# A change to a kernel

A Trainium2 kernel in raw Bass. Each change is traced through the code before it is run; then its result is given, and at the end why.

## The inputs

From the reference program:

~~~python
D_MODEL = 1024
BATCH = 1
SEQ = 512
DEPTH = 1
MEM_LEN = 256
CONV_CH = D_MODEL
CONV_K = 31
DIFF_HEADS = D_MODEL // 128
DIFF_HEAD_DIM = 64
DIFF_V_DIM = 2 * DIFF_HEAD_DIM
DIFF_WIDTH = DIFF_HEADS * DIFF_V_DIM
X_HEADS = 4
X_HEAD_DIM = D_MODEL // X_HEADS
X_WIDTH = X_HEADS * X_HEAD_DIM
N_BRANCH = 3
Q_BLOCK = 128
IN_SIZES = (
    2 * CONV_CH,
    CONV_CH,
    DIFF_WIDTH,
    DIFF_WIDTH,
    DIFF_WIDTH,
    DIFF_WIDTH,
    X_WIDTH,
    X_WIDTH,
    N_BRANCH * D_MODEL,
)
IN_COLS = sum(IN_SIZES)
IN_SPLITS = tuple(int(c) for c in np.cumsum(IN_SIZES)[:-1])
MIX_A = D_MODEL // 2
MIX_B = D_MODEL - MIX_A
CHUNK = 128
A_GROUPS = 4
A_GROUP_DIM = MIX_A // A_GROUPS
B_HEAD_DIM = 64
B_HEADS = MIX_B // B_HEAD_DIM
LORA_W = 64
LORA_A = 64
LORA_G = 160
RWKV_COLS = 3 * MIX_B + LORA_W + LORA_A + LORA_G
IN_COLS_2 = 2 * MIX_A + RWKV_COLS
FFN_HIDDEN = ((8 * D_MODEL + 3 * 256 - 1) // (3 * 256)) * 256
ALPHA = (2 * DEPTH) ** 0.25
LN_EPS = 1e-5
def setup_inputs(seed=0):
    out = dict(first_inputs(seed))
    for name, value in second_inputs(seed + 1).items():
        if name != "x":
            out[name + "_2"] = value
    return out
def setup_inputs(seed=0):
    import zlib
    import numpy as np
    out = dict(_drawn_inputs(seed))
    spreads = {}
    factors = {'mem_norm_g': 8.0,
     'conv_dw_b': 7.106,
     'conv_ln_g': 5.176,
     'conv_ln_b': 31.511,
     'diff_qn_g': 4.538,
     'diff_kn_g': 4.833,
     'lambda_q1': 3.237,
     'lambda_q2': 200.0,
     'diff_subln_g': 4.407,
     'x_qn_g': 8.0,
     'x_kn_g': 8.0,
     'emb_ln_b_2': 2.793,
     'b_ada_2': 4.839,
     'sg_ln_g_2': 29.589,
     'sg_ln_b_2': 64.0,
     'b_s_2': 7.138,
     'w_up_2': 8.0,
     'a0_2': 8.0,
     'a_up_2': 3.065,
     'k_k_2': 182.474,
     'k_a_2': 8.0,
     'r_k_2': 3.428,
     'lnx_g_2': 28.423,
     'lnx_b_2': 64.0,
     'ln1_b_2': 2.82,
     'ln2_b_2': 2.905}
    for name, (base, spread) in spreads.items():
        noise = np.random.default_rng([zlib.crc32(name.encode()), seed]).standard_normal(out[name].shape)
        drawn = base * np.exp(spread * noise) if base else spread * noise
        out[name] = __import__('jax').numpy.asarray(drawn.astype(out[name].dtype))
    for name, factor in factors.items():
        out[name] = (out[name] * factor).astype(out[name].dtype)
    return out
~~~

## The kernel

This version passes the check below. Parts that the changes do not touch are left out, as marked.

~~~python
import itertools
import math
import numpy as np
import concourse.bass as bass
from concourse import mybir
FP32 = mybir.dt.float32
FP32R = mybir.dt.float32r
ACT = mybir.ActivationFunctionType
ALU = mybir.AluOpType
AX = mybir.AxisListType.X
P = 128
D = 1024
S = 512
M = 256
KT = D // P
TT = S // P
# ... lines 17 to 20 left out
HALF = 64
# ... lines 22 to 24 left out
MIX = D // 2
FW = MIX // P
# ... lines 27 to 29 left out
CHUNK = 64
NC = S // CHUNK
UNIT = 1024
OFFSET = 64
MASKED = -1e30
LOG2_SHIFT = 20
LN_EXP = "natural_log_exp_and_others"
# ... lines 37 to 46 stand in the diff
SUM_OF = {"T2": "S2", "T3": "S3", "T1": "S1", "B22": "S4"}
AHEAD = 4
GATES_AT = 17
ROW_SPOT = {"emb": "even", "ln1": "odd", "ln2": "even", "sg": "sg"}
Y_AT_STEP = {8: (0, 1), 9: (2,), 10: (3,), 11: (4,), 12: (5,), 13: (6,)}
COLUMN_VECTORS = [
    ("norm_g", D), ("mem_norm_g", D), ("conv_dw_b", D), ("conv_ln_g", D), ("conv_ln_b", D),
    ("diff_qn_g", HALF), ("diff_kn_g", HALF), ("diff_subln_g", P), ("x_qn_g", X_DIM), ("x_kn_g", X_DIM),
    ("emb_ln_g_2", D), ("emb_ln_b_2", D), ("mu_shift_2", 1824), ("w0_2", MIX), ("a0_2", MIX),
# ... lines 56 to 76 left out
        for pair in range(KT // 2):
# ... lines 78 to 92 left out
        for half, pair in KEY_PAIRS.get(n, ()):
# ... lines 94 to 148 left out
    def up(self, *key):
        self.count += self.step
        if self.counting:
            assert key not in self.value, key
            self.value[key] = self.count
        assert self.value[key] == self.count, key
        return self.sem, self.step
    def at(self, *key):
        return self.sem, self.value.get(key, 1) if self.counting else self.value[key]
# ... lines 158 to 162 left out
    def up(self):
        self.count += 1
        return self.sem, 1
# ... lines 166 to 172 left out
    def take(self, engine, signal, *key):
        if self.free is not None:
            engine.wait_ge(*self.free[0].at(*self.free[1]))
        self.free = (signal, key)
        return self.ap
# ... lines 178 to 180 left out
    def take(self, engine, use, signal, *key):
        place = self.places[self.uses % len(self.places)]
        self.uses += 1
        assert self.of.get(use, place.ap) is place.ap, use
        self.of[use] = place.ap
        return place.take(engine, signal, *key)
# ... lines 187 to 195 left out
class Map:
    def __init__(self, nc, at, end):
        self.nc, self.at, self.end = nc, at, end
    def __call__(self, name, shape, dtype=FP32):
        size = 4 * math.prod(shape[1:])
        size = -(-size // 32) * 32
        assert self.at + size <= self.end, (name, self.at + size - self.end)
        got = self.nc.alloc_sbuf_tensor_at(name, shape, dtype, offset=self.at)
        self.at += size
        return got
    def pair(self, name, shape):
        return self(name + "_hi", shape, FP32R), self(name + "_lo", shape, FP32R)
def view(t):
    return t.bitcast(FP32)
def interleave(*tasks):
    tasks = list(tasks)
    while tasks:
        for task in list(tasks):
            if next(task, tasks) is tasks:
                tasks.remove(task)
def build(nc, dram, out):
# ... lines 217 to 231 left out
    def chain(name):
        chains.append(Chain(nc.alloc_semaphore(name)))
        return chains[-1]
# ... lines 235 to 247 left out
    here = Map(nc, parts_at + OFFSET, usable.at)
    half_weights = [here.pair(f"half_weight{n}", [P, UNIT]) for n in range(SPLIT)]
    scratch = [usable(f"scratch{n}", [P, S]) for n in range(8)]
# ... lines 251 to 258 left out
    Y_AT = usable.at
    H_AT = Y_AT + 16384 + OFFSET
    B_AT = H_AT + 32768
    M_AT = B_AT + 32768
    END = nc.sbuf_usable_end
    here = Map(nc, Y_AT, H_AT)
    y_T = here("y_T", [P, KT, S])
    assert parts_at % 512 == H_AT % 512
    here = Map(nc, H_AT, B_AT)
    h_T = here.pair("h_T", [P, KT, S])
    here = Map(nc, B_AT, M_AT)
# ... lines 270 to 272 left out
    here = Map(nc, B_AT, M_AT)
# ... lines 274 to 279 left out
    here = Map(nc, cross_at, END)
    u_pad = [here(f"conv_in{n}", [P, PAD + S]) for n in range(2)]
    here = Map(nc, cross_at, END)
# ... lines 283 to 289 left out
    here = Map(nc, mem_at, kx_at)
    junk = here("junk", [P, D])
    here = Map(nc, mem_at, kx_at)
    q_x = [here.pair(f"q_x{n}", [P, 2, S]) for n in range(2)]
    here = Map(nc, kx_at, vx_at)
    x_in = [here(f"x_in{t}", [P, D]) for t in range(TT)]
    here = Map(nc, vx_at, END)
    mem_in = [here(f"mem_in{t}", [P, D]) for t in range(MT)]
    here = Map(nc, cross_at, END)
# ... lines 299 to 307 left out
    here = Map(nc, qd_at, END)
    late_gates = [here(f"late_gate{n}", [P, S]) for n in range(4)]
    second = Map(nc, M_AT, END)
    x_rows = [second(f"x_rows{t}", [P, D]) for t in range(TT)]
    const_at = second.at
    lora_in = second("lora_in", [P, S])
    gd_T = second("gd_T", [P, 2, S])
    lora_w = second("lora_w", [P, MIX])
    g_up = second("g_up", [P, 2, MIX])
    keep = second("keep", [P, S])
    mask = second("mask", [P, 2 * CHUNK])
# ... lines 319 to 332 stand in the diff
    here = Map(nc, B_AT, M_AT)
    h2_T = here.pair("h2_T", [P, KT, S])
    here = Map(nc, Y_AT + OFFSET, H_AT)
    y_a = here.pair("y_a", [P, FW, S])
    here = Map(nc, H_AT, B_AT)
    AR = here("AR", [P, FW, 2, S])
# ... lines 339 to 355 stand in the diff
    here, there = Map(nc, Y_AT, H_AT), Map(nc, B_AT, M_AT)
    early_parts = {label: (here if n < 2 else there).pair(f"early_weight{n}", [P, UNIT]) for n, label in enumerate(EARLY)}
    here = Map(nc, H_AT, B_AT)
    h3_T = here.pair("h3_T", [P, KT, S])
    here = Map(nc, const_at, END)
# ... lines 361 to 368 left out
    here = Map(nc, B_AT, M_AT)
# ... lines 370 to 372 left out
    here = Map(nc, Y_AT + OFFSET, H_AT)
# ... lines 374 to 379 left out
    here = Map(nc, B_AT + 16384, M_AT)
    h3_full = here("h3_full", [P, KT, S])
    here = Map(nc, Y_AT, H_AT)
    full_sums = {name: here(f"full_sum_{name}", [P, KT // 2, M]) for name in ("S1", "S2", "S3")}
    full_sums["S4"] = full_sums["S1"]
    here = Map(nc, H_AT, B_AT)
    last_squares = here("last_squares", [P, D])
    there = Map(nc, sums_at, sums_end)
    hidden_hi_of = [there(f"hidden_hi{n}", [P, S], FP32R) for n in range(16)]
    hidden_hi_of += [here(f"hidden_hi{n}", [P, S], FP32R) for n in range(16, FT)]
    banks = [nc.alloc_psum_tensor(f"bank{n}", [P, 512], FP32) for n in range(8)]
    bank_places = [Place(bank[:, :]) for bank in banks]
    def bank_ring(numbers):
# ... lines 393 to 399 stand in the diff
    conv_places, silu_ring = ring([bank[:, :] for bank in banks[4:6]]), ring([bank[:, :] for bank in (banks[7], banks[5])])
    wide = bank_ring((0, 1, 2, 4, 5, 6, 7))
    seven_places = {part: bank_ring((n,)) for part, n in (("B11", 0), ("T2", 1), ("T3", 2), ("T1", 4), ("T4", 5))}
    whole_places = {"ffn_g": bank_ring((3,)), "ffn_u": bank_ring((6,))}
    gate_places = bank_ring((7,))
    half_places, last_places = bank_ring((0, 1, 2, 3)), bank_ring((3, 4, 5, 6, 7, 0, 1, 2))
    places = [Place(t[:, :]) for t in (*scratch, *more)]
    def place_ring(numbers, extra=()):
        rings.append(Ring([places[n] for n in numbers] + [Place(t[:, :]) for t in extra]))
        return rings[-1]
    conv_gate_ring, sq_ring, conv_r_ring = place_ring((0, 1)), place_ring((2, 3, 4, 6, 7)), place_ring((5,))
    norm_ring, norm_ring_q = place_ring((8, 9)), place_ring((8, 9))
    x_gate_ring, p_ring, merge_ring = place_ring((0, 1, 2, 3)), place_ring((4, 5, 6, 7)), place_ring((8, 9, 10, 0, 1))
    norm_ring_d, d_gate_ring, o_ring = place_ring((0, 1)), place_ring((2, 3)), place_ring((4,))
    last_merge_ring = place_ring((0, 1), late_gates)
# ... lines 415 to 423 stand in the diff
    for n in range(SPLIT):
        slot = half_weights[n]
        half_slots += [tuple(t[:, half * S:(half + 1) * S] for t in slot) for half in range(2)]
    half_slots.append(tuple(t[:, :] for t in last_part))
    f_logw, f_wall, f_total, s_sq = scratch[0], scratch[3], scratch[5], scratch[4:6]
    gate_tiles = {2: scratch[0:2], 5: scratch[5:7]}
    def column(name, n=0):
        at = COLUMN_AT[name] + n
# ... lines 432 to 442 left out
    class Mix:
        def __init__(self, part):
            self.part = part
        def __getitem__(self, key):
            lanes, k, tokens = key
# ... lines 448 to 505 left out
    sg_mixed, sg_out, ya_hi, ya_lo = signal("sg_mixed"), signal("sg_out"), signal("ya_hi"), signal("ya_lo")
    shift_own, shift_done, lora_ready = signal("rwkv_own_token"), signal("rwkv_shifted"), signal("lora_ready")
    pe_f, act_f, dve_f = signal("feature_pe"), signal("feature_act"), signal("feature_dve")
# ... lines 509 to 524 left out
    def mm3(pe, o, lhs, rhs, start, stop, onto=False):
        pe.matmul(o, lhs[0], rhs[0], start=start, stop=False, skip_group_check=onto)
        pe.matmul(o, lhs[0], rhs[1], start=False, stop=False, skip_group_check=onto)
        return pe.matmul(o, lhs[1], rhs[0], start=False, stop=stop, skip_group_check=onto)
    def activate(act, o, i, func, bias=0.0, scale=1.0, accum=None):
        if func in (ACT.Exp, ACT.Ln) and table[0] != LN_EXP:
            act.preload_act_table_set(LN_EXP)
            table[0] = LN_EXP
        elif func not in (ACT.Exp, ACT.Ln, ACT.Copy, ACT.Square, ACT.Identity):
            table[0] = func
        if accum is None:
            return act.activation(o, i, func, bias=bias, scale=scale)
        return act.activation(o, i, func, bias=bias, scale=scale, accum_out=accum)
# ... lines 538 to 549 left out
    def feed_hi(act, count=1):
        for _ in range(count):
# ... lines 552 to 559 left out
            elif plan[u][0] == EARLY[2]:
                act.wait_ge(*yb_lo.at(FW - 1))
# ... lines 562 to 568 left out
        return weight_lo_pool.at(u) if u in by_pool else weight_lo.at(u)
# ... lines 570 to 732 left out
    def feature_unit(pe, label, bank, rhs, width=S, mid=None, ready=None, mid_at=KT // 2):
# ... lines 734 to 744 left out
    def first_units(pe, what, labels, rhs):
# ... lines 746 to 748 left out
        def products(g, features):
            tokens = turned_columns(g)
# ... lines 751 to 819 left out
        for pair in range(KT // 2):
            pe_turn_pair(pe, what, tiles, g, pair)
    def pe_first_unit(pe, label):
        bank, (hi, lo) = unit_bank(pe, label), parts[turn_of[index[label]]]
        def products(g, k):
            tokens = turned_columns(g)
# ... lines 826 to 828 left out
        for pair in range(KT // 2):
# ... lines 830 to 866 left out
        bank = square_places.take(pe, "conv_sq", conv_r) if g == 0 else square_places["conv_sq"]
# ... lines 868 to 890 left out
        for half, pair in KEY_PAIRS.get(n, ()):
# ... lines 892 to 912 left out
        bank = side.take(pe, ("xs", h, t), expd, "x", h, t)
# ... lines 914 to 920 left out
        bank = side.take(pe, ("xt", h, t), p_lo, "x", h, t)
# ... lines 922 to 926 left out
        bank = side.take(pe, ("xo", h, c), o_gated, "x", h, c)
# ... lines 928 to 1000 left out
        bank = side.take(pe, ("dt", h, t), p_lo, "d", h, t)
# ... lines 1002 to 1006 left out
        bank = side.take(pe, ("do", h), o_normed, h)
# ... lines 1008 to 1015 left out
        bank = stats.take(pe, ("do", h), o_r, h)
# ... lines 1017 to 1019 left out
        bank = stats.take(pe, (what, h), norm_r, what, h)
# ... lines 1021 to 1093 left out
    def pe_second_in(pe):
# ... lines 1095 to 1097 left out
        out_banks = []
        for pair in range(KT // 2):
            token_unit(pe, ("pv", 0), pair, out_banks, h2_T, lambda t: side.take(pe, ("pv", t), sg_gelu, t))
        head = head_features(lambda f: pe_features(pe, f), lambda f: pe_tokens(pe, f))
        for i, n in enumerate(SHIFT_ORDER):
# ... lines 1103 to 1109 stand in the diff
                for g in range(4):
# ... lines 1111 to 1123 stand in the diff
        bank = feature_banks(f).take(pe, ("a", f), act_f, f, "a")
        pe.matmul(bank, lora_w[HALF:P, cols], lora_in[HALF:P, :], start=True, stop=True).then_inc(*pe_f.up(f, "a"))
        yield
        bank = stats.take(pe, ("kk", f), dve_f, f, "clamped")
        pe.wait_ge(*act_f.at(f, "sq"))
        pe.matmul(bank, ones_head[:, :], f_sq[f][:, :], start=True, stop=True).then_inc(*pe_f.up(f, "kk"))
# ... lines 1130 to 1132 left out
        yield
        yield
        yield
    def pe_tokens(pe, f):
        bank = stats.take(pe, ("bonus", f), dve_f, f, "bonus")
# ... lines 1138 to 1144 stand in the diff
                pe.wait_ge(*shift_done.at(8 + f))
            for i in range(TT):
                done = pe.transpose(bank[:, cut(i)], source[:, cut(i)], ident[:, :])
            done.then_inc(*pe_f.up(f, "tok", n))
            if n % 2:
                yield
    def pe_square(pe, bank, lhs, rhs, m, rows, lanes):
        return pe.matmul(bank[lanes, cut(m, CHUNK)], lhs(m, rows), rhs(m, rows), start=True, stop=True)
    def pe_squares(pe, bank, lhs, rhs, crossed=False, turned=False):
# ... lines 1154 to 1157 left out
    def pe_level(pe, banks, Y, V, table, crossed):
        for m in range(8):
            for part in range(2):
                rows = cut(part ^ crossed, CHUNK)
# ... lines 1162 to 1175 left out
    def pe_chunks(pe, f):
        LM0, LM1, X, Y, V, AL = work[f % 2]
        K_tok, V_tok = tokens[f % 2]
        table, masked, rows_of, identity = chunk_parts(f)
        pe.wait_ge(*dve_f.at(f, "K"))
        def matrices(source):
            pair = [wide.take(pe, ("LM", f, source, j), dve_c, f, "masked", source, j) for j in range(2)]
            for n in range(TT):
# ... lines 1184 to 1190 stand in the diff
        matrices(0)
        yield
        for level in range(6):
            bank = wide.take(pe, ("V", f, level), dve_c, f, "V", level)
            if level == 0:
# ... lines 1196 to 1219 left out
            pe.wait_ge(*act_f.at(f, "tok", 3))
# ... lines 1221 to 1226 left out
        pair = [wide.take(pe, ("GH", f, half), (act_c, dve_c)[half], f, "GH", half) for half in range(2)]
# ... lines 1228 to 1238 left out
        pair = [wide.take(pe, ("QP", f, part), dve_c, f, "Q", part) for part in range(2)]
        pe.wait_ge(*act_c.at(f, "GH", 0))
        pe.wait_ge(*dve_c.at(f, "GH", 1))
        for n in range(TT):
            for j in range(2):
                for part in range(2):
                    m, lanes, heads = TT * j + n, cut(part, CHUNK), head_rows(j)
# ... lines 1246 to 1249 left out
        pair = [wide.take(pe, ("ZY", f, part), act_c, f, "y0", part) for part in range(2)]
        for first, second in (("BH", "KV"), ("HR", "VR")):
            for n in range(TT):
                for name in (first, second):
                    for j in range(2):
                        for part in range(2):
                            m, lanes, heads = TT * j + n, cut(part, CHUNK), head_rows(j)
# ... lines 1257 to 1270 left out
    def pe_states(pe, f):
        P_T, Z = chunk_state[f % 2]
        Q_f, y0 = AR[:, f, 1, :], k_T[:, f, :]
        for c in range(1, NC - 1):
# ... lines 1275 to 1280 left out
            for j in range(2):
                heads = head_rows(j)
# ... lines 1283 to 1285 left out
        bank = state_banks(f).take(pe, ("later", f), dve_s, f, "later")
        pe.wait_ge(*dve_s.at(f, "state", NC - 2))
        pe.wait_ge(*dve_c.at(f, "Q", 1))
        for c in range(1, NC):
            for j in range(2):
                heads = head_rows(j)
# ... lines 1292 to 1294 left out
        bank = state_banks(f).take(pe, ("mean", f), dve_s, f, "centred")
        pe.wait_ge(*dve_s.at(f, "later"))
        pe.matmul(bank, ones_head[:, :], y0, start=True, stop=True).then_inc(*pe_s.up(f, "mean"))
        yield
        bank = state_banks(f).take(pe, ("var", f), act_s, f, "r")
        pe.wait_ge(*act_s.at(f, "sq"))
# ... lines 1301 to 1306 stand in the diff
        yield
    def shift_target(n):
        if n < 12:
# ... lines 1310 to 1321 stand in the diff
    def pe_rwkv(pe):
        pe.wait_ge(*masks_ready.at())
        pe.wait_ge(*ident_ready.at(1))
        rwkv_rounds(lambda f: pe_features(pe, f), lambda f: pe_tokens(pe, f), lambda f: pe_chunks(pe, f),
                    lambda f: pe_states(pe, f), lambda: pe_out_steps(pe), lambda v: pe_gate_rows(pe, v))
# ... lines 1327 to 1334 left out
    def pe_out_steps(pe):
        pe.wait_ge(*ya_lo.at(TT - 1))
        for pair in range(KT // 2 - 1):
# ... lines 1338 to 1341 left out
    def pe_second_out(pe):
        pe.wait_ge(*yb_lo.at(FW - 1))
# ... lines 1344 to 1361 left out
    def pe_sevens(pe, n):
        blocks = {"B11": (0, firsts), "T4": (KT // 2, lasts), "B21": (KT // 2, firsts)}
        def moving(part, k):
            if part in SUM_OF:
                return tuple(t[:, k, :] for t in sums[SUM_OF[part]])
            at, tokens = blocks[part]
            return tuple(t[:, at + k, tokens] for t in h3_T)
        def product_of(part, bank, start=True):
# ... lines 1370 to 1426 left out
    def act_root(act, o, i, log, scale, bias, got):
        activate(act, log, i, ACT.Ln, bias=bias, scale=scale).then_inc(*act_own.up())
        act.wait_ge(*act_own.last())
        activate(act, o, log, ACT.Exp, scale=-0.5).then_inc(*got)
    def act_square_rows(act, what, t, source, loaded):
        act.wait_ge(*loaded.at())
        activate(act, junk[:, :], source[:, :], ACT.Square, accum=spot(what, "sq", t)).then_inc(*act_own.up())
# ... lines 1434 to 1437 left out
    def act_turned(act, what, hi, gain, g, k):
        act.wait_ge(*turned.at(what, g, turned_last(what, k)))
        activate(act, hi[:, k, turned_columns(g)], turned_bank(what, g, k), ACT.Copy, scale=column(gain, k)).then_inc(
            *turned_hi.up(what, g, k))
    def act_take(act, label, o, func):
        act.wait_ge(*product.at(*label))
        activate(act, o, units[label], func).then_inc(*taken["act"].up(*label))
    def act_norm_root(act, what, h, bank, o, size, width=S):
        act.wait_ge(*norm_sum.at(what, h))
        act_root(act, o[:, 0:width], bank[:, 0:width], o[:, 0:width], 1.0 / size, EPS6, norm_r.up(what, h))
    def act_branch_hi(act, name, n, source, step):
        act.wait_ge(*step)
        act.activation(branch[0][:, n, :], source, ACT.Copy).then_inc(*branch_hi.up(name, n))
    def act_program(act):
# ... lines 1452 to 1463 left out
        for n in range(KT - 1):
# ... lines 1465 to 1481 left out
            if n == 0:
# ... lines 1483 to 1485 left out
                activate(act, silu_row[:, :], silu_row[:, :], ACT.Silu).then_inc(*silu_row_ready.up())
# ... lines 1487 to 1499 left out
    def act_key_squares(act, half):
        for t in range(MT):
            o = norm_ring.take(act, ("xk", half, t), key_turned, 2 * half + 1)
            act.wait_ge(*product.at("xk", half, "tile", t))
            for m in range(2):
                activate(act, o[:, cut(m, X_DIM)], key_places["xk", half, t][:, cut(m, X_DIM)], ACT.Square,
                         accum=spot("xk", half, "sq", n=4)[:, 2 * t + m:2 * t + m + 1]).then_inc(*act_own.up())
# ... lines 1507 to 1659 left out
    def act_differential(act):
# ... lines 1661 to 1667 left out
        def turns(h, t):
# ... lines 1669 to 1671 left out
            act.activation(a_T[0][:, 0:t + 1, cut(t)], grid(side["dt", h, t][:, 0:(t + 1) * P]), ACT.Copy).then_inc(
# ... lines 1673 to 1682 left out
        def o_square(h):
            o = o_ring.take(act, h, o_gated, "d", h)
            act.wait_ge(*value.at("d", h))
            act.activation(o, side["do", h], ACT.Square).then_inc(*o_sq.up(h))
# ... lines 1687 to 1694 left out
        activate(act, lam[:, 2:4], lam[:, 0:2], ACT.Exp).then_inc(*lam_exp.up())
        for h in range(HEADS):
# ... lines 1697 to 1731 left out
            if h in DV_AT:
                half = DV_AT[h]
                feed_hi(act, KT // 2)
                for t in range(TT):
# ... lines 1736 to 1738 left out
                    act.activation(v_d[0][:, t, :], side["dv", half, t], ACT.Copy).then_inc(*v_hi.up("d", half, t))
# ... lines 1740 to 1788 left out
    def act_modulated(act, what, hi, n, g, features):
# ... lines 1790 to 1792 left out
        for k in features:
            gain, shift = fold[:, 2 * n, k:k + 1], fold[:, 2 * n + 1, k:k + 1]
            if k % 2 and what == "ln1":
                activate(act, hi[:, k, turned_columns(g)], turned_bank(what, g, k), ACT.Identity, bias=shift, scale=gain).then_inc(
# ... lines 1797 to 1802 left out
            activate(act, modulated_full(what, g, k), turned_bank(what, g, k), ACT.Identity, bias=shift, scale=gain).then_inc(
# ... lines 1804 to 1825 left out
    def act_second_in(act):
# ... lines 1827 to 1835 left out
        for t in range(TT):
            v = sg_ring.take(act, t, sg_lo, t)
            act.wait_ge(*product.at("pv", 0, "tile", t))
            activate(act, v, side["pv", t], ACT.Gelu_apprx_tanh).then_inc(*sg_gelu.up(t))
        head = head_features(lambda f: act_features(act, f), lambda f: act_tokens(act, f))
        for i, n in enumerate(SHIFT_ORDER):
            feed_hi(act)
            act.wait_ge(*product.at("rwkv", n))
            activate(act, shift_target(n), units["rwkv", n], ACT.Copy, scale=spot("one_minus_mu", n=15)[:, n:n + 1]).then_inc(
                *shift_own.up(n))
            if i < TT:
                act_row_root(act, "sg", i, EPS5)
                if i:
                    act.wait_ge(*sg_mixed.at(i - 1))
                act.wait_ge(*sg_out.at(i, "shifted"))
                act.activation(v_sg[0][:, :], sg_ring[i], ACT.Copy).then_inc(*sg_hi.up(i))
            if 4 <= i < 4 + TT:
# ... lines 1853 to 1862 stand in the diff
        act.wait_ge(*pe_f.at(f, "w"))
        if f:
            act.wait_ge(*dve_f.at(f - 1, "A"))
        activate(act, f_logw[:, :], feature_banks(f)["w", f], ACT.Sigmoid, bias=column("w0_2", f)).then_inc(*act_f.up(f, "log_w"))
        act.wait_ge(*pe_f.at(f, "a"))
        activate(act, f_a[f][:, :], feature_banks(f)["a", f], ACT.Sigmoid, bias=column("a0_2", f)).then_inc(*act_f.up(f, "a"))
        act.wait_ge(*shift_done.at(4 + f))
        if f == 2:
            act.wait_ge(*pe_f.at(0, "bonus"))
        act.activation(f_sq[f][:, :], k_T[:, f, :], ACT.Square, scale=column("k_k_2", f)).then_inc(*act_f.up(f, "sq"))
        yield
        act.wait_ge(*dve_f.at(f, "before"))
        activate(act, f_logw[:, :], f_logw[:, :], ACT.Exp).then_inc(*act_f.up(f, "w_before"))
        yield
        act.wait_ge(*dve_f.at(f, "clamped"))
        activate(act, f_sq[f][:, :], f_sq[f][:, :], ACT.Ln, scale=2.0 ** LOG2_SHIFT).then_inc(*act_own.up())
        act.wait_ge(*act_own.last())
        activate(act, f_sq[f][:, :], f_sq[f][:, :], ACT.Exp, bias=SHIFT, scale=-0.5).then_inc(*act_f.up(f, "kk_r"))
        yield
        if f:
            act.wait_ge(*dve_f.at(f - 1, "ke"))
        activate(act, f_wall[:, :], f_total[:, :], ACT.Exp).then_inc(*act_f.up(f, "w_all"))
        yield
        act.wait_ge(*dve_f.at(f, "last_w"))
        activate(act, f_wall[:, :], f_total[:, :], ACT.Exp, scale=-1.0).then_inc(*act_f.up(f, "inverse"))
        yield
        act.wait_ge(*dve_f.at(f, "to_end"))
        activate(act, f_wall[:, :], f_wall[:, :], ACT.Exp).then_inc(*act_f.up(f, "end"))
        yield
        yield
    def act_tokens(act, f):
        LM0, AL = work[f % 2][0], work[f % 2][5]
        by_head = "p (n j c) -> p n j c"
        for n in range(4):
# ... lines 1897 to 1903 stand in the diff
                o, bank = LM0[:, :, :, 2 * CHUNK:3 * CHUNK].rearrange("p j n c -> p n j c"), bank.rearrange(by_head, j=2, c=CHUNK)
            else:
                o, bank = tokens[f % 2][n - 2][:, :, :], grid(bank)
            act.activation(o, bank, ACT.Copy).then_inc(*act_f.up(f, "tok", n))
            if n % 2:
                yield
    def act_chunks(act, f):
# ... lines 1911 to 1915 left out
        for level in range(1, 6):
            yield
            if level < 5:
                act.wait_ge(*pe_c.at(f, "X", level))
                act.activation(X, grid(wide["X", f, level], CHUNK), ACT.Copy).then_inc(*act_c.up(f, "X", level))
            else:
                act.wait_ge(*pe_c.at(f, "LkV"))
                act.activation(X, grid(wide["LkV", f], CHUNK), ACT.Copy).then_inc(*act_c.up(f, "LkV"))
            act.wait_ge(*pe_c.at(f, "Y", level))
            act.activation(Y[:, :, :], grid(wide["Y", f, level], CHUNK), ACT.Copy).then_inc(*act_c.up(f, "Y", level))
            yield
        act.wait_ge(*pe_c.at(f, "GH", 0))
        act.activation(AL[:, 0:TT, :, :], wide["GH", f, 0].rearrange("p (m two c) -> p m two c", two=2, c=CHUNK), ACT.Copy).then_inc(
# ... lines 1929 to 1931 left out
        for part in range(2):
# ... lines 1933 to 1935 left out
            act.activation(by_part(Z, part), grid(wide["ZY", f, part][:, 0:4 * CHUNK], CHUNK), ACT.Copy).then_inc(
# ... lines 1937 to 1941 left out
    def act_states(act, f):
# ... lines 1943 to 1948 left out
        act.activation(s_sq[f % 2][:, :], k_T[:, f, :], ACT.Square).then_inc(*act_s.up(f, "sq"))
# ... lines 1950 to 1954 left out
        act.activation(y_b[:, f, 0, :], k_T[:, f, :], ACT.Copy).then_inc(*yb_hi.up(f))
# ... lines 1956 to 1998 left out
    def act_whole(act, n):
# ... lines 2000 to 2004 left out
        activate(act, gate, whole_places["ffn_g"][n], ACT.Silu).then_inc(*gate_taken.up(n))
# ... lines 2006 to 2008 left out
    def act_sevens(act, n):
# ... lines 2010 to 2018 left out
        activate(act, gate[:, lasts], gate_half, ACT.Silu).then_inc(*seven_act.up(n, "C21"))
        act_parts(act, n + 1, 4, 5)
        act.wait_ge(*used.at(n, "B21"))
        activate(act, gate[:, firsts], seven_places["B11"][n][:, 0:M], ACT.Silu).then_inc(*seven_act.up(n, "C11"))
# ... lines 2023 to 2037 left out
    def act_ffn(act):
# ... lines 2039 to 2056 left out
        for t in range(TT):
            mean, square = last_spots(t)
            act.wait_ge(*last_mean.at(t))
            activate(act, last_squares[:, :], x_rows[t][:, :], ACT.Square, bias=mean, accum=square).then_inc(*act_own.up())
            act.wait_ge(*act_own.last())
            act_root(act, spot(ROW_SPOT["ln2"], t, "r"), square, spot(ROW_SPOT["ln2"], t, "ln"), 1.0 / D, EPS5, row_root.up("ln2", t))
    def mult(dve, o, a, b):
        return dve.tensor_tensor(o, a, b, ALU.mult)
# ... lines 2065 to 2073 left out
    def dve_square_rows(dve, what, t, source, loaded):
        dve.wait_ge(*loaded.at())
        dve.scalar_tensor_tensor(out=dve_junk, in0=source[:, :], scalar=1.0, in1=source[:, :], op0=ALU.mult, op1=ALU.mult,
                                 accum_out=spot(what, "sq", t)).then_inc(*row_squared.up(t))
    def dve_root_rows(dve, what, t, source):
        dve.wait_ge(*rooted.at(what, t))
        dve.tensor_scalar(source[:, :], source[:, :], spot(what, "r", t), None, ALU.mult).then_inc(*row_ready.up(what, t))
    def dve_branch_lo(dve, name, n, source):
        dve_rest(dve, branch[1][:, n, :], source, branch[0][:, n, :], branch_hi.at(name, n)).then_inc(*branch_lo.up(name, n))
    def dve_piece_stat(dve, what, t, source, pieces, n):
        found = spot(ROW_SPOT[what], t, "stats", n=6 * pieces)
        dve.bn_stats(found[:, 6 * n:6 * n + 6], source[:, cut(n, 512)]).then_inc(*dve_own.up())
    def dve_row_stat(dve, what, t, source, pieces, done=0):
# ... lines 2087 to 2299 left out
    def dve_differential(dve):
# ... lines 2301 to 2315 left out
        def mix(h, t):
            n = (t + 1) * P
            s0, s1 = s_ring["s", h, t, 0][:, 0:n], s_ring["s", h, t, 1][:, 0:n]
            inverse, second = spot("d", h % 2, t, "inverse", n=2), spot("d", h % 2, t, "second")
# ... lines 2320 to 2325 left out
            fused(dve, s0, s1, second, s0, ALU.mult, ALU.add).then_inc(*mixed.up("d", h, t))
# ... lines 2327 to 2335 left out
        def out_gated(h):
            dve.wait_ge(*o_r.at(h))
            fused(dve, o_ring[h], side["do", h], o_gain, o_ring[h], ALU.mult, ALU.mult).then_inc(*o_normed.up(h))
# ... lines 2339 to 2347 left out
        dve.tensor_scalar(q_gain, column("diff_qn_g"), HALF ** -0.5, None, ALU.mult).then_inc(*dve_own.up())
# ... lines 2349 to 2354 left out
        for h in range(HEADS):
# ... lines 2356 to 2387 left out
            if h in DV_AT:
                half = DV_AT[h]
                feed_lo(dve, KT // 2)
                for t in range(TT):
                    dve_rest(dve, v_d[1][:, t, :], side["dv", half, t], v_d[0][:, t, :], v_hi.at("d", half, t)).then_inc(
# ... lines 2393 to 2430 left out
    def dve_fold(dve):
# ... lines 2432 to 2436 left out
        dve.tensor_scalar(one_minus_ka[:, :], vector_columns("k_a_2", FW), -1.0, 1.0, ALU.mult, ALU.add).then_inc(*dve_own.up())
# ... lines 2438 to 2496 left out
    def dve_second_in(dve):
        dve_rest(dve, w_sp[1][:, :], w_s[:, :], w_sp[0][:, :], wsp_hi.at()).then_inc(*wsp_lo.up())
        dve.wait_ge(*rows_loaded.at("emb", 1, 1))
        for n in range(4):
            if n >= 2:
                feed_lo(dve)
            for half in range(2):
                dve_gain_rows(dve, "emb", n, half, rows).then_inc(*moved.up("emb", n, half))
        feed_lo(dve, KT // 2)
        head = head_features(lambda f: dve_features(dve, f), lambda f: dve_tokens(dve, f))
        for i, n in enumerate(SHIFT_ORDER):
            feed_lo(dve)
# ... lines 2509 to 2523 stand in the diff
            head_steps(head, i)
    def dve_spatial(dve, t):
        v = sg_ring[t]
        dve.wait_ge(*sg_gelu.at(t))
        dve_row_stat(dve, "sg", t, v, 1)
        dve_row_norm(dve, "sg", t, v, dve_own.up())
        if t == 0:
            dve.wait_ge(*rows_loaded.at("sg", 2))
        dve.wait_ge(*dve_own.last())
        mult(dve, v, v, rows[0][:, :]).then_inc(*dve_own.up())
        dve.wait_ge(*dve_own.last())
        dve.tensor_tensor(v, v, rows[1][:, :], ALU.add).then_inc(*sg_out.up(t, "shifted"))
        dve_rest(dve, v_sg[1][:, :], v, v_sg[0][:, :], sg_hi.at(t)).then_inc(*sg_lo.up(t))
    def dve_features(dve, f):
# ... lines 2538 to 2541 left out
        dve.wait_ge(*shift_done.at(4 + f))
        dve.wait_ge(*act_f.at(f, "log_w"))
        dve.tensor_scalar(f_logw[:, :], f_logw[:, :], -math.exp(-0.5), None, ALU.mult).then_inc(*dve_own.up())
        dve.wait_ge(*dve_own.last())
        dve.tensor_tensor_scan(f_total[:, :], keep[:, :], f_logw[:, :], 0.0, ALU.mult, ALU.add).then_inc(*dve_f.up(f, "total"))
        dve.wait_ge(*dve_f.at(f, "total"))
        dve.tensor_tensor(f_logw[:, :], f_total[:, :], f_logw[:, :], ALU.subtract).then_inc(*dve_f.up(f, "before"))
        yield
        dve.wait_ge(*pe_f.at(f, "kk"))
        dve.tensor_scalar(f_sq[f][:, :], stats["kk", f], 1e-24, None, ALU.max).then_inc(*dve_f.up(f, "clamped"))
        yield
# ... lines 2553 to 2560 stand in the diff
        mult(dve, f_kk[f][:, :], f_kk[f][:, :], f_a[f][:, :]).then_inc(*dve_f.up(f, "b"))
        yield
        dve.tensor_scalar(f_a[f][:, :], f_a[f][:, :], column("k_a_2", f), one_minus_ka[:, f:f + 1], ALU.mult, ALU.add).then_inc(
            *dve_own.up())
        dve.wait_ge(*dve_own.last())
        mult(dve, f_a[f][:, :], f_a[f][:, :], K_f).then_inc(*dve_f.up(f, "k"))
        dve.wait_ge(*dve_f.at(f, "k"))
        fused(dve, f_sq[f][:, :], R_f, column("r_k_2", f), f_a[f][:, :], ALU.mult, ALU.mult).then_inc(*dve_f.up(f, "rk"))
        yield
        dve.wait_ge(*act_f.at(f, "w_all"))
        mult(dve, R_f, R_f, f_wall[:, :]).then_inc(*dve_f.up(f, "R"))
        dve.tensor_copy(grid(last_w, 1), grid(f_wall[:, :], CHUNK)[:, :, CHUNK - 1:CHUNK]).then_inc(*dve_f.up(f, "last_w"))
        by_chunk = grid(f_total[:, :], CHUNK)
# ... lines 2574 to 2582 stand in the diff
                          ALU.subtract).then_inc(*dve_f.up(f, "to_end"))
        yield
        dve.wait_ge(*act_f.at(f, "end"))
        mult(dve, f_kk[f][:, :], f_kk[f][:, :], f_wall[:, :]).then_inc(*dve_f.up(f, "be"))
        mult(dve, f_a[f][:, :], f_a[f][:, :], f_wall[:, :]).then_inc(*dve_f.up(f, "ke"))
        yield
    def dve_tokens(dve, f):
        V_f = v_T[:, f, :]
        yield
        dve.wait_ge(*pe_f.at(f, "tok", 3))
        mult(dve, V_f, stats["bonus", f], V_f).then_inc(*dve_f.up(f, "bonus"))
        yield
    def dve_chunks(dve, f):
# ... lines 2596 to 2598 left out
        def masks(source):
            for j in range(2):
                dve.wait_ge(*pe_c.at(f, "LM", source, j))
                if source == 0 and j == 0 and f > 1:
                    dve.wait_ge(*pe_c.at(f - 2, "ZY", 1))
                mult(dve, (LM0, LM1)[source][:, j, :, 0:2 * CHUNK], grid(wide["LM", f, source, j]), spread(mask[:, :], TT)).then_inc(
# ... lines 2605 to 2610 left out
        for level in range(6):
            dve.wait_ge(*pe_c.at(f, "V", level))
            mult(dve, (V if level else X)[:, :, :], grid(wide["V", f, level], CHUNK), spread(levels[:, level, :], 8)).then_inc(
# ... lines 2614 to 2619 left out
            if level == 4:
                if f > 1:
                    dve.wait_ge(*pe_s.at(f - 2, "later"))
                else:
                    dve.wait_ge(*pe_f.at(1, "tok", 3))
                dve.wait_ge(*dve_f.at(f, "last_w"))
# ... lines 2626 to 2629 left out
        dve.tensor_copy(AL[:, TT:2 * TT, :, :], wide["GH", f, 1].rearrange("p (m two c) -> p m two c", two=2, c=CHUNK)).then_inc(
# ... lines 2631 to 2633 left out
        for part in range(2):
            dve.wait_ge(*pe_c.at(f, "QP", part))
            o = by_part(P_T, part)
            dve.tensor_tensor(o, grid(wide["QP", f, part])[:, :, CHUNK:2 * CHUNK], o, ALU.add).then_inc(*dve_c.up(f, "P", part))
        for part in range(2):
            o = by_part(grid(AR[:, f, 1, :], CHUNK), part)
            dve.tensor_tensor(o, grid(wide["QP", f, part])[:, :, 0:CHUNK], o, ALU.add).then_inc(*dve_c.up(f, "Q", part))
        yield
        yield
    def dve_states(dve, f):
        P_T, Z = chunk_state[f % 2]
        y0 = k_T[:, f, :]
        for c in range(1, NC - 1):
            dve.wait_ge(*pe_s.at(f, "state", c))
            dve.tensor_tensor(Z[:, c, :], Z[:, c, :], state_banks(f)["state", f, c][:, 0:HALF], ALU.add).then_inc(*dve_s.up(f, "state", c))
# ... lines 2649 to 2655 left out
        fused(dve, y0, state_banks(f)["mean", f], -1.0 / HALF, y0, ALU.mult, ALU.add).then_inc(*dve_s.up(f, "centred"))
# ... lines 2657 to 2762 left out
        up = up_tiles[n % 2]
# ... lines 2764 to 2902 left out
        at = COLUMN_AT[name]
        packed.reshape(-1)[at * P:at * P + v.size] = v
    return np.ascontiguousarray(packed.T)
def kernel(**inputs):
# ... lines 2907 to 2914 left out
    for name in ("lambda_q1", "lambda_k1", "lambda_q2", "lambda_k2"):
        plain(name, name, (1, HALF))
    for name, size in (("emb_ln_g", D), ("emb_ln_b", D), ("ln1_g", D), ("ln1_b", D), ("ln2_g", D), ("ln2_b", D),
                       ("sg_ln_g", MIX), ("sg_ln_b", MIX), ("b_s", MIX)):
        plain(name, name + "_2", (1, size))
    plain("w_up", "w_up_2", (64, MIX))
# ... lines 2921 to 2927 stand in the diff
    out = nc.dram_tensor("out", (S, D), FP32, kind="ExternalOutput").ap()
    build(nc, dram, out)
    result = run_bass_kernel_spmd(nc, [{"in_" + n: a for n, a in arrays.items()}], core_ids=[0])
    return result.results[0]["out"].reshape(1, S, D)
~~~

## The check

Each version is built for the chip and then run in the instruction-level simulator with its race detector on. The run must end, and the outputs must be finite and agree with the reference within bounds. A version can fail by a data race, a semaphore race, a deadlock, NaN or inf, wrong values, a read of memory that it has not written, or a refusal by the build. The simulator fills memory that was never written with NaN and refuses most reads of bytes that still belong to an earlier tile. The race detector takes semaphore waits and drains, with what follows from them, as order. Queue order serves between TensorE's matmuls and transposes, except in the row-tile case below; on another engine it does not order a compute instruction's write after an earlier compute instruction's read, whatever the distance. It also counts as data races, when nothing orders them, two engines on one PSUM bank and 32-partition quadrant, reads included; two matmuls from different row tiles of one tiling mode into one bank and quadrant; and two Pool instructions in which different Q7 cores both read or both write the same 16 partitions, the cores being counted from each operand's start partition. A wait on an engine's compute instruction covers its earlier compute instructions. Most reads of SBUF or PSUM bytes last written under another tensor's name are refused, padding included.

## Change 1, to the kernel above

~~~diff
--- before.py
+++ after.py
@@ -37,10 +37,9 @@
 RAW, SPLIT = 4, 3
 LEAD = {1: 5, 2: 6}
 DV_AT = {0: 0, 5: 1}
-SHIFT_ORDER = (12, 13, 14, 0, 4, 1, 5, 8, 9, 2, 6, 10, 3, 7, 11)
+SHIFT_ORDER = (12, 4, 0, 13, 14, 8, 5, 1, 9, 6, 2, 10, 7, 3, 11)
 OUT_FEEDS = (4, 8, 12)
-HEAD_STEPS = {6: 1, 7: 3, 8: 2, 9: 2, 10: 2, 11: 2, 12: 2, 13: 2, 14: 2}
-PE_HEAD_STEPS = HEAD_STEPS | {10: 0, 11: 4}
+HEAD_STEPS = {3: 1, 4: 2, 5: 2, 6: 3, 7: 2, 8: 2, 9: 2, 10: 3, 11: 2, 12: 2, 13: 2, 14: 2}
 SEVENS = tuple(n for n in range(2, FT) if n % 3)
 STEPS = ("B11", "T2", "T3", "T1", "T4", "B21", "B22")
 HALVES = ("g0", "g1", "u0", "u1")
@@ -319,14 +318,16 @@
     levels = second("levels", [P, 6, CHUNK])
     ident_2 = second("ident_2", [P, CHUNK], FP32R)
     Bw_at = second.at
-    Bw = [second(f"Bw{n}", [P, S]) for n in range(2)]
+    Bw = [second(f"Bw{n}", [P, S]) for n in range(3)]
     loose_at = second.at
     here = Map(nc, loose_at, END)
-    u_T = here("u_T", [P, FW, S])
-    v_sg = here.pair("v_sg", [P, MIX])
+    here.at = END // 64 * 64 - 34 * 1024
     w_s = here("w_s", [P, 4 * P])
     w_sp = here.pair("w_sp", [P, 4 * P])
+    v_sg = here.pair("v_sg", [P, MIX])
     rows = [here(f"rows{n}", [P, S]) for n in range(4)]
+    v_tiles = [here(f"v_tile{n}", [P, S]) for n in range(TT)]
+    u_T = here("u_T", [P, FW, S])
     here = Map(nc, Bw_at, loose_at)
     wide_mask = here("wide_mask", [P, 2, P])
     wide_levels = here("wide_levels", [P, 6, P])
@@ -339,17 +340,15 @@
     k_T = here("k_T", [P, FW, S])
     v_T = here("v_T", [P, FW, S])
     here, there = Map(nc, B_AT, M_AT), Map(nc, loose_at, END)
+    f_sq, f_a, f_kk = ([scratch[n], None, scratch[n], None] for n in (2, 1, 6))
+    f_sq[1], f_a[1], f_kk[1] = (there(f"f_{c}1", [P, S]) for c in ("sq", "a", "kk"))
     work, tokens = [], []
     for n in range(2):
         LM0, LM1 = there(f"LM{n}a", [P, 2, TT, 3 * CHUNK]), here(f"LM{n}k", [P, 2, TT, 2 * CHUNK])
         V, Y, AL = here(f"V{n}", [P, 8, CHUNK]), here(f"Y{n}", [P, 8, CHUNK]), there(f"AL{n}", [P, 8, 2, CHUNK])
         work.append((LM0, LM1, AL[:, :, 1, :], Y, V, AL))
         tokens.append([(here if n else there)(f"tok{n}{c}", [P, TT, P]) for c in "kv"])
-    state_at = there.at
     chunk_state = [(here(f"P_T{n}", [P, NC, CHUNK]), here(f"Z{n}", [P, NC, CHUNK])) for n in range(2)]
-    there = Map(nc, state_at, END)
-    f_sq, f_a, f_kk = ([scratch[n], None, scratch[n], None] for n in (2, 1, 6))
-    f_sq[1], f_a[1], f_kk[1] = (there(f"f_{c}1", [P, S]) for c in ("sq", "a", "kk"))
     f_sq[3], f_a[3], f_kk[3] = scratch[7], here("f_a3", [P, S]), here("f_kk3", [P, S])
     here = Map(nc, H_AT, B_AT)
     y_b = here("y_b", [P, FW, 2, S], FP32R)
@@ -393,7 +392,7 @@
         rings.append(Ring([bank_places[n] for n in numbers]))
         return rings[-1]
     units, stats, side = bank_ring((0, 1, 2)), bank_ring((3,)), bank_ring((4, 5, 6, 7))
-    feature_places = bank_ring((4, 5, 6, 7))
+    mixed_places, feature_places = bank_ring((4, 5)), bank_ring((6, 7))
     row_places = bank_ring((4, 5, 6, 7, 3, 1, 2))
     mem_places, key_places = bank_ring((6, 7)), bank_ring((6, 7))
     value_places, square_places = bank_ring((0, 4, 1, 6)), bank_ring((5,))
@@ -415,9 +414,9 @@
     act_ring, modulated_ring = place_ring((0, 1)), place_ring((2, 3, 4))
     up_tiles, gate_half, third_sum = scratch[2:4], scratch[4][:, 0:M], scratch[4][:, M:S]
     first_copy, second_sum = scratch[7][:, 0:M], scratch[7][:, M:S]
-    sg_ring = place_ring((0, 1, 2, 3))
+    sg_ring = place_ring((), v_tiles)
     s_ring = place_ring((), (*scratch[5:8], *more))
-    s_out_ring, product_ring = place_ring((), (scratch[7], scratch[6])), place_ring((), scratch[5:8])
+    s_out_ring, product_ring = place_ring((), (scratch[7], scratch[4])), place_ring((), scratch[5:8])
     final_ring = place_ring((), (scratch[7], *scratch[0:4]))
     firsts, lasts = slice(0, M), slice(M, S)
     half_slots = []
@@ -1103,7 +1102,7 @@
             feature_unit(pe, ("rwkv", n), units.take(pe, ("rwkv", n), shift_done, n), h2_T)
             if 2 <= i < 2 + TT:
                 t = i - 2
-                bank = side.take(pe, ("sg", t), sg_out, t)
+                bank = mixed_places.take(pe, ("sg", t), sg_out, t)
                 if t == 0:
                     pe.wait_ge(*wsp_lo.at())
                 pe.wait_ge(*sg_lo.at(t))
@@ -1111,13 +1110,17 @@
                     done = mm3(pe, bank[:, cut(g)], (v_sg[0][:, cut(g)], v_sg[1][:, cut(g)]),
                                (w_sp[0][:, cut(g)], w_sp[1][:, cut(g)]), True, True)
                 done.then_inc(*sg_mixed.up(t))
-            head_steps(head, i, PE_HEAD_STEPS)
+            head_steps(head, i)
     def feature_banks(f):
+        return feature_places if f < 3 else wide
+    def token_banks(f):
         return feature_places if f < 2 else wide
+    def weighted(f):
+        return Bw[2 if f == 2 else f % 2]
     def pe_features(pe, f):
         cols = cut(f)
         if f == 0:
-            pe.wait_ge(*lora_ready.at("gd"))
+            pe.wait_ge(*lora_ready.at("tanh"))
             pe.wait_ge(*lora_loaded.at(3))
         bank = feature_banks(f).take(pe, ("w", f), act_f, f, "log_w")
         pe.matmul(bank, lora_w[0:HALF, cols], lora_in[0:HALF, :], start=True, stop=True).then_inc(*pe_f.up(f, "w"))
@@ -1138,7 +1141,7 @@
         pe.wait_ge(*dve_f.at(f, "rk"))
         pe.matmul(bank, ones_head[:, :], f_sq[f][:, :], start=True, stop=True).then_inc(*pe_f.up(f, "bonus"))
         for n, (source, step) in enumerate(((AR[:, f, 0, :], "A"), (f_kk[f][:, :], "be"), (f_a[f][:, :], "ke"), (v_T[:, f, :], None))):
-            bank = feature_banks(f).take(pe, ("tok", f, n), act_f, f, "tok", n)
+            bank = token_banks(f).take(pe, ("tok", f, n), act_f, f, "tok", n)
             if step:
                 pe.wait_ge(*dve_f.at(f, step))
             else:
@@ -1184,7 +1187,7 @@
                 for part in range(2):
                     for j in range(2):
                         heads, tok = head_rows(j), slice(n * P + part * CHUNK, n * P + (part + 1) * CHUNK)
-                        lhs = Bw[f % 2][heads, tok] if source == 0 else k_T[heads, f, tok]
+                        lhs = weighted(f)[heads, tok] if source == 0 else k_T[heads, f, tok]
                         done = pe.matmul(pair[j][cut(part, CHUNK), cut(n)], lhs, AR[heads, f, :, tok], start=True, stop=True)
                         if n == TT - 1 and part == 1:
                             done.then_inc(*pe_c.up(f, "LM", source, j))
@@ -1301,6 +1304,8 @@
         pe.matmul(bank, ones_head[:, :], s_sq[f % 2][:, :], start=True, stop=True).then_inc(*pe_s.up(f, "var"))
         yield
         bank = state_banks(f).take(pe, ("gate", f), dve_s, f, "y")
+        if f == 0:
+            pe.wait_ge(*lora_ready.at("gd"))
         for n in range(2):
             done = pe.matmul(bank, g_up[:, n, cut(f)], gd_T[:, n, :], start=n == 0, stop=n == 1)
         done.then_inc(*pe_s.up(f, "gate"))
@@ -1310,12 +1315,12 @@
             return (AR[:, n % 4, 1, :], k_T[:, n % 4, :], v_T[:, n % 4, :])[n // 4]
         return lora_in[:, :] if n == 12 else gd_T[:, n - 13, :]
     def head_features(features, tokens):
-        return itertools.chain(features(0), features(1), tokens(0), tokens(1))
+        return itertools.chain(features(0), features(1), tokens(0), features(2), tokens(1))
     def head_steps(head, i, steps=HEAD_STEPS):
         for _ in range(steps.get(i, 0)):
             next(head, None)
     def rwkv_rounds(features, tokens, chunks, states, out_steps, gate_rows):
-        interleave(chunks(0), chunks(1), itertools.chain(features(2), features(3)))
+        interleave(chunks(0), chunks(1), features(3))
         interleave(itertools.chain(tokens(2), tokens(3)), chunks(2), chunks(3), states(0), states(1))
         interleave(states(2), states(3), out_steps())
         gate_rows(2)
@@ -1853,10 +1858,12 @@
                 t = i - 4
                 act.wait_ge(*sg_out.at(t, "gated"))
                 act.activation(y_a[0][:, :, cut(t)], grid(s_out_ring[t]), ACT.Copy).then_inc(*ya_hi.up(t))
-            if i == 4:
+            if i == 3:
                 act_identity(act)
+                act.wait_ge(*shift_done.at(12))
+                activate(act, lora_in[0:HALF, :], lora_in[0:HALF, :], ACT.Tanh).then_inc(*lora_ready.up("tanh"))
+            if i == 6:
                 act.wait_ge(*shift_done.at(14))
-                activate(act, lora_in[0:HALF, :], lora_in[0:HALF, :], ACT.Tanh).then_inc(*lora_ready.up("tanh"))
                 activate(act, gd_T[:, :, :], gd_T[:, :, :], ACT.Sigmoid).then_inc(*lora_ready.up("gd"))
             head_steps(head, i)
     def act_features(act, f):
@@ -1897,7 +1904,7 @@
             act.wait_ge(*pe_f.at(f, "tok", n))
             if n == 0 and f > 1:
                 act.wait_ge(*pe_c.at(f - 2, "ZY", 1))
-            bank = feature_banks(f)["tok", f, n]
+            bank = token_banks(f)["tok", f, n]
             if n == 0:
                 o, bank = AL[:, :, 0, :].rearrange("p (j n) c -> p n j c", n=TT), bank.rearrange(by_head, j=2, c=CHUNK)
             elif n == 1:
@@ -2509,15 +2516,15 @@
             o, p = shift_target(n), units["rwkv", n]
             dve.wait_ge(*shift_own.at(n))
             fused(dve, o[:, 1:S], p[:, 0:S - 1], column("mu_shift_2", n), o[:, 1:S], ALU.mult, ALU.add).then_inc(*shift_done.up(n))
-            if i < TT:
-                dve_spatial(dve, i)
             if 3 <= i < 3 + TT:
                 t = i - 3
                 s = s_out_ring.take(dve, t, ya_lo, t)
                 dve.wait_ge(*sg_mixed.at(t))
-                dve.tensor_tensor(s, side["sg", t], rows[2][:, :], ALU.add).then_inc(*sg_out.up(t))
+                dve.tensor_tensor(s, mixed_places["sg", t], rows[2][:, :], ALU.add).then_inc(*sg_out.up(t))
                 dve.wait_ge(*sg_out.at(t))
                 mult(dve, grid(s), grid(s), u_T[:, :, cut(t)]).then_inc(*sg_out.up(t, "gated"))
+            if i < TT:
+                dve_spatial(dve, i)
             if 4 <= i < 4 + TT:
                 t = i - 4
                 dve_rest(dve, y_a[1][:, :, cut(t)], grid(s_out_ring[t]), y_a[0][:, :, cut(t)], ya_hi.at(t)).then_inc(*ya_lo.up(t))
@@ -2553,8 +2560,6 @@
         dve.wait_ge(*act_f.at(f, "kk_r"))
         if f == 2:
             dve.wait_ge(*pe_f.at(0, "tok", 1))
-        if f == 0:
-            dve.wait_ge(*ya_lo.at(TT - 1))
         fused(dve, f_kk[f][:, :], K_f, column("k_k_2", f), f_sq[f][:, :], ALU.mult, ALU.mult).then_inc(*dve_f.up(f, "kk"))
         dve.wait_ge(*dve_f.at(f, "kk"))
         fused(dve, A_f, f_kk[f][:, :], -1.0, f_logw[:, :], ALU.mult, ALU.mult).then_inc(*dve_f.up(f, "A"))
@@ -2574,9 +2579,9 @@
         dve.tensor_copy(grid(end_sum, 1), by_chunk[:, :, CHUNK - 1:CHUNK]).then_inc(*dve_own.up())
         yield
         dve.wait_ge(*act_f.at(f, "inverse"))
-        if f > 1:
+        if f == 3:
             dve.wait_ge(*pe_c.at(f - 2, "LM", 1, 1))
-        mult(dve, Bw[f % 2][:, :], f_kk[f][:, :], f_wall[:, :]).then_inc(*dve_f.up(f, "Bw"))
+        mult(dve, weighted(f)[:, :], f_kk[f][:, :], f_wall[:, :]).then_inc(*dve_f.up(f, "Bw"))
         mult(dve, K_f, f_a[f][:, :], f_wall[:, :]).then_inc(*dve_f.up(f, "K"))
         dve.wait_ge(*dve_f.at(f, "K"))
         dve.tensor_tensor(grid(f_wall[:, :], CHUNK), grid(end_sum, 1).broadcast_to([P, NC, CHUNK]), by_chunk,
@@ -2921,7 +2926,7 @@
     plain("a_up", "a_up_2", (64, MIX))
     plain("g_up", "g_up_2", (160, MIX))
     arrays["w_s"] = np.ascontiguousarray(np.asarray(inputs["w_s_2"])[0].transpose(2, 0, 1))
-    nc = bacc.Bacc("TRN2", target_bir_lowering=False, num_devices=1)
+    nc = bacc.Bacc("TRN2", target_bir_lowering=False, num_devices=1, dynamic_dma_scratch_size=8192)
     dram = {}
     for name, a in arrays.items():
         dram[name] = nc.dram_tensor("in_" + name, a.shape, FP32, kind="ExternalInput").ap()
~~~

### Trace

1. The diff, in its order:
- `SHIFT_ORDER` is permuted. `HEAD_STEPS` now starts at i = 3, and `PE_HEAD_STEPS` goes.
- `Bw` has three tiles (2 KiB more per partition). `w_s`, `w_sp`, `v_sg`, `rows`, new `v_tiles` and `u_T` move to the last 34 KiB before `END`.
- `f_sq[1]`, `f_a[1]`, `f_kk[1]` move to the front of `there`.
- `mixed_places` is banks 4, 5; `feature_places` is banks 6, 7.
- `sg_ring` uses `v_tiles`; `s_out_ring` uses `scratch[7]`, `scratch[4]`.
- PE takes `mixed_places` for "sg" and uses plain `HEAD_STEPS`. `token_banks` and `weighted` are new.
- `pe_features(0)` waits for "tanh" where it waited for "gd"; the "gd" wait moves to `pe_states(0)`.
- `features(2)` joins the head; `rwkv_rounds` starts with `features(3)` alone.
- ACT issues Tanh at i = 3 and Sigmoid at i = 6 (both were at i = 4).
- DVE runs `dve_spatial` after the mixing block.
- The `ya_lo` wait before f = 0's "kk" goes. The `Bw` wait holds for f = 3 only.
- The builder gets `dynamic_dma_scratch_size=8192`.

2. Step count. `act_features` yields after sq, w_before, kk_r, w_all, inverse, end, and once more: 7. `act_tokens` yields twice. The head is 3·7 + 2·2 = 25. The new table sums to 1+2+2+3+2+2+2+3+2+2+2+2 = 25, so the head is used up exactly. The cumulative count is 1 at i = 3, 3 at i = 4, 8 at i = 6, 17 at i = 10, 25 at i = 14.

3. Shift order. 4 now precedes 0, so `shift_done.at(4 + f)` no longer covers R_f. Is `fused(dve, f_sq[f], R_f, ...)` unordered after R's own shift? For f = 0 the shift n = 0 is at i = 2, and the head begins at i = 3. The DVE waits on its own `dve_f.at(f, "k")` directly before that read, a later DVE instruction, which covers the earlier shift. For f = 1, n = 1 is at i = 7 and the "rk" step is the 11th or so, at i = 8. For f = 2, n = 2 is at i = 10, and `features(2)` starts with step 17 at i = 10, after that shift. The "k" wait closes it.

4. Moved tiles in bytes: `w_s` 2048, `w_sp` 4096, `v_sg` 4096, `rows` 8192, `v_tiles` 8192, `u_T` 8192: 34816 = 34·1024, which ends at `END // 64 * 64`. `there` takes 6144 + 6144 + 4096 + 4096 + 6144 + 4096 = 30720. `loose_at` rests on left-out lines, so the overlap cannot be formed. If the f = 1 tiles fall over `w_sp`, the first of them is written by ACT after `pe_f.at(1, "a")`, which PE issues at i = 6, after its last "sg" matmul at i = 5. The loads of the moved rows have their waits in left-out lines.

5. Scratch. `s_out_ring` no longer holds `scratch[6]`, which is `f_kk[0]`, so the removed `ya_lo` wait guarded nothing that remains there. `scratch[7]` is `f_sq[3]`; ACT writes it after `shift_done.at(7)` (DVE at i = 12), and the DVE's last `s_out_ring` read is at i = 7. That closes.

6. `features(2)` in the head reuses f = 0 tiles. `f_sq` waits for `pe_f.at(0, "bonus")`, and `f_kk` for `pe_f.at(0, "tok", 1)`. ACT writes `f_a[2]` after its own wait on `pe_f.at(0, "tok", 3)` in `act_tokens(0)`. `Bw[2]` has no earlier reader of an f = 0 kind. These close.

7. Early waits of the head across engines. At PE i = 3 the printed body runs: the product n = 13, then `if 2 <= i < 2 + TT` with t = 1, ending in `sg_mixed.up(1)`, then `head_steps(head, 3)`, which makes one step. `features(0)` is first in the chain, so this enters `pe_features(pe, 0)` and reaches `pe.wait_ge(*lora_ready.at("tanh"))` before its first yield. `sg_mixed.up(2)` is issued only at i = 4 (t = i − 2 = 2), behind that wait on the PE queue.

8. Is "tanh" reachable on ACT with `sg_mixed` at 2? ACT at i = 3: it copies the shift n = 13, then `if i < TT` holds (3 < 4). There it runs `act_row_root(act, "sg", 3, EPS5)`, then `if i: act.wait_ge(*sg_mixed.at(i - 1))`, that is `sg_mixed.at(2)`, and then the wait for "shifted". Only after this block comes `if i == 3:` with `act_identity`, `act.wait_ge(*shift_done.at(12))` and the Tanh that raises `lora_ready.up("tanh")`.

9. The values: t = 0 at PE i = 2 and t = 1 at PE i = 3 have completed, two of the three steps that `sg_mixed.at(2)` asks for. Only PE's `done.then_inc(*sg_mixed.up(t))` supplies the third, at PE i = 4. PE cannot get there before the Tanh. ACT cannot reach the Tanh before that third step. The Trainium skill's PSUM page states that ScalarE's queue is strict FIFO, and that on TensorE only LDWEIGHTS is pulled ahead while MATMULs start and complete in program order. Neither queue can pass its blocked wait.

10. Could another path break the ring? `lora_ready.up("tanh")` appears once in the printed lines, in this block. The generator is lazy, but `next(head, None)` at i = 3 runs it to its first yield, which lies after the "a" matmul. Before the change PE's first head step came at i = 6 and Tanh at i = 4, so PE had passed i = 4 and 5 by then. The cycle is new.

11. Do DVE or earlier steps fail first? At i = 0 to 2 PE has no head step. ACT i = 1 waits for `sg_mixed.at(0)` (PE i = 2), and ACT i = 2 waits for `sg_mixed.at(1)` (PE i = 3, issued before its head step). DVE i = 3 needs `sg_mixed.at(0)`, which is present. All close up to i = 3.

12. Other places. The `Bw[1]` wait `pe_c.at(1, "LM", 1, 1)` for f = 3 sits in the sixth feature step and rests on left-out PE lines. Banks 4 to 7 are shared through the same `bank_places`, so `take` still waits for the previous user.

13. Weighing: the ring between PE (`lora_ready` "tanh" before `sg_mixed.up(2)`) and ACT (`sg_mixed.at(2)` before Tanh) holds on every schedule and is met at i = 3 of the shift loop. The address questions of step 4 are only possible and rest on left-out lines. The forecast is that the run cannot end: a deadlock.

Verdict before the run: it deadlocks (chance of passing: 3 in 100).

### Result

The version deadlocked.

~~~text
DeadlockException: Deadlock detected!
simulate(): machine quiescent with 6 timeline(s) still parked — deadlock:
  Core 0: ACT waits for PE, PE waits for ACT.
  Core 0: ACT is stuck at I-2510 (EventSemaphore, just before kernel.py:1856): sg_mixed (Sem198) is 2 and must be >= 3. PE I-12780 (Matmult, kernel.py:527) would add 1, but comes 40 instructions after I-12737, where PE is stuck; 1 more instruction would add to it.
  Core 0: PE is stuck at I-12737 (EventSemaphore, just before kernel.py:1126): lora_ready (Sem204) is 0 and must be >= 1. ACT I-2515 (Activation, kernel.py:535) would add 1, but comes 5 instructions after I-2510, where ACT is stuck; 1 more instruction would add to it.
  Core 0: SP is stuck at I-725 (DMACopy, kernel.py:618): weight_lo (Sem110) is 102 and must be >= 103. DVE I-5771 (TensorTensor, kernel.py:572) would add 1, but comes 5 instructions after I-5761, where DVE is stuck; 39 more instructions would add to it.
  Core 0: PL is stuck at I-7665 (DMACopy, kernel.py:724): residual_moved (Sem234) is 8 and must be >= 16. DVE I-6235 (TensorTensor, kernel.py:2071) would add 1, but comes 272 instructions after I-5761, where DVE is stuck; 23 more instructions would add to it.
  Core 0: DVE is stuck at I-5761 (TensorTensor, kernel.py:2076): sg_hi (Sem196) is 3 and must be >= 4. ACT I-2511 (Activation, kernel.py:1856) would add 1, but comes 1 instruction after I-2510, where ACT is stuck.
~~~

## Trying a fix

Steps 7 to 9 of the trace found this ring: ACT I-2510 holds `sg_mixed` at 2 of 3, PE I-12737 holds `lora_ready` at 0 of 1. DVE's `sg_hi` wait follows from ACT's. The Tanh must come before ACT's `sg_mixed.at(2)`; its input is ready from i = 0.

~~~diff
--- before.py
+++ after.py
@@ -1861,4 +1861,5 @@
             if i == 3:
                 act_identity(act)
+            if i == 2:
                 act.wait_ge(*shift_done.at(12))
                 activate(act, lora_in[0:HALF, :], lora_in[0:HALF, :], ACT.Tanh).then_inc(*lora_ready.up("tanh"))
~~~

At the end of ACT's i = 2 the Tanh follows only `sg_mixed.at(1)`, which PE raises before its first head step. `shift_done.at(12)` comes from DVE at i = 0. PE then reaches i = 4 and supplies `sg_mixed.at(2)`. `act_identity` keeps its place, and the head counts stay 25. The overlap of the moved tiles with the f = 1 tiles and the left-out waits may hide a second fault, but the printed order of the head closes, so passing is more likely. Chance of passing: 72 in 100.

The patched version passed the check.

The run confirms that raising "tanh" before ACT's wait on `sg_mixed.at(2)` ends the deadlock; the patched version was not run on a chip. The patch cures the fault and keeps the change's tables, tiles and rings; only the Tanh moves up a trip. "follows only `sg_mixed.at(1)`" is false: `act.wait_ge(*sg_out.at(i, "shifted"))` at i = 2 also precedes it, and DVE supplies that at its own i = 2.

## Why change 1 failed

The rule is that a signal must not stand behind a wait whose own supplier stands behind a wait for that signal. It comes from the code's wait order together with the message.

Before the change the old tables gave PE its first head step at i = 6, after the last `sg_mixed.up`, so the Tanh at i = 4 had no such supplier behind it.

A chip would hang too: the Trainium skill's PSUM page gives ScalarE a strict FIFO queue and has matmuls start in program order.

The trace in hindsight. Steps 7 to 9 decided it, and they hold. Recounted, the head is 25 steps, the moved tiles 34816 bytes and the `there` tiles 30720 bytes.

Step 4 left the address overlap open because `loose_at` rests on left-out lines; step 12 rested on left-out PE lines for the `Bw` wait. The patched version keeps both arrangements, so the simulator accepts them; the failing run stopped too early to show either.

To carry over. When a table of interleaved steps or an instruction that signals is moved between loop trips, list for each affected trip, on each engine, every wait that stands before the signal and every signal that stands behind the new wait. A ring across two in-order queues deadlocks on every schedule.
